# A change to a kernel

A Trainium2 kernel in Tile. Each change is traced through the code before it is run; then its result is given, and at the end why.

## The inputs

From the reference program:

~~~python
D_MODEL = 2048
BATCH = 1
SEQ = 256
DEPTH = 1
PLE_DIM = 256
D_FF = 5632
RET_HEADS = 8
RET_DK = 128
RET_DV = 256
RET_CHUNK = 128
RET_THETA = 10000.0
ATT_HEADS = 16
ATT_KV_HEADS = 4
ATT_DH = 64
WINDOW = 128
ATT_BLOCK = 128
ROPE_THETA = 500000.0
ROPE_DIMS = ATT_DH // 4
LN_EPS = 1e-5
GN_EPS = 1e-5
RET_QK = RET_HEADS * RET_DK
RET_V = RET_HEADS * RET_DV
ATT_Q = ATT_HEADS * ATT_DH
ATT_KV = ATT_KV_HEADS * ATT_DH
IN_SIZES = (RET_QK, RET_QK, RET_V, RET_V, ATT_Q, ATT_KV, ATT_KV, D_MODEL, D_MODEL)
D_IN = sum(IN_SIZES)
SPLIT_POINTS = tuple(int(v) for v in np.cumsum(IN_SIZES)[:-1])
kernel_name = "hybrid_retention_swa_sink_macaron_deepnorm"
_drawn_inputs = setup_inputs
def setup_inputs(seed: int = 0) -> dict:
    key = jax.random.key(seed)
    ks = jax.random.split(key, 20)
    f32 = jnp.float32
    beta = (8.0 * DEPTH) ** -0.25
    def nrm(k, shape, scale):
        return jax.random.normal(k, shape, f32) * scale
    x = jax.random.normal(ks[0], (BATCH, SEQ, D_MODEL), f32)
    p = jax.random.normal(ks[1], (DEPTH, BATCH, SEQ, PLE_DIM), f32)
    offset = jax.random.randint(ks[2], (BATCH, 1), 0, 4096, dtype=jnp.int32)
    positions = offset + jnp.arange(SEQ, dtype=jnp.int32)[None, :]
    ln_g = 1.0 + nrm(ks[3], (DEPTH, 4, D_MODEL), 0.02)
    ln_b = nrm(ks[4], (DEPTH, 4, D_MODEL), 0.02)
    w_ffn1_gu = nrm(ks[5], (DEPTH, D_MODEL, 2 * D_FF), D_MODEL ** -0.5)
    w_ffn1_down = nrm(ks[6], (DEPTH, D_FF, D_MODEL), beta * D_FF ** -0.5)
    w_in = nrm(ks[7], (DEPTH, D_MODEL, D_IN), D_MODEL ** -0.5)
    ret_gn_g = 1.0 + nrm(ks[8], (DEPTH, RET_V), 0.02)
    att_sinks = nrm(ks[9], (DEPTH, ATT_HEADS), 1.0)
    w_ret_out = nrm(ks[10], (DEPTH, RET_V, D_MODEL), RET_V ** -0.5)
    w_att_out = nrm(ks[11], (DEPTH, ATT_Q, D_MODEL), ATT_Q ** -0.5)
    w_mix_out = nrm(ks[12], (DEPTH, D_MODEL, D_MODEL), beta * D_MODEL ** -0.5)
    w_ffn2_gu = nrm(ks[13], (DEPTH, D_MODEL, 2 * D_FF), D_MODEL ** -0.5)
    w_ffn2_down = nrm(ks[14], (DEPTH, D_FF, D_MODEL), beta * D_FF ** -0.5)
    w_ple_gate = nrm(ks[15], (DEPTH, D_MODEL, D_MODEL), D_MODEL ** -0.5)
    w_ple_proj = nrm(ks[16], (DEPTH, PLE_DIM, D_MODEL), beta * PLE_DIM ** -0.5)
    return {"x": x, "p": p, "positions": positions, "ln_g": ln_g, "ln_b": ln_b,
            "w_ffn1_gu": w_ffn1_gu, "w_ffn1_down": w_ffn1_down, "w_in": w_in,
            "ret_gn_g": ret_gn_g, "att_sinks": att_sinks, "w_ret_out": w_ret_out,
            "w_att_out": w_att_out, "w_mix_out": w_mix_out, "w_ffn2_gu": w_ffn2_gu,
            "w_ffn2_down": w_ffn2_down, "w_ple_gate": w_ple_gate, "w_ple_proj": w_ple_proj}
def setup_inputs(seed=0):
    import zlib
    import numpy as np
    out = dict(_drawn_inputs(seed))
    spreads = {}
    factors = {}
    for name, (base, spread) in spreads.items():
        noise = np.random.default_rng([zlib.crc32(name.encode()), seed]).standard_normal(out[name].shape)
        drawn = base * np.exp(spread * noise) if base else spread * noise
        out[name] = __import__('jax').numpy.asarray(drawn.astype(out[name].dtype))
    for name, factor in factors.items():
        out[name] = (out[name] * factor).astype(out[name].dtype)
    return out
~~~

## The kernel

This version passes the check below. Parts that the changes do not touch are left out, as marked.

~~~python
from contextlib import ExitStack
import concourse.bass as bass
import concourse.tile as tile
from concourse import mybir
from concourse._compat import with_exitstack
from concourse.masks import make_identity
F32 = mybir.dt.float32
F32R = mybir.dt.float32r
I32 = mybir.dt.int32
U16 = mybir.dt.uint16
AF = mybir.ActivationFunctionType
ALU = mybir.AluOpType
PSUM = bass.MemoryType.PSUM
P = 128
S = 256
# ... lines 16 to 21 left out
LN_EPS = 1e-5
GN_EPS = 1e-5
KD = D // P
KF = FF // P
HELD_MIX = 4
FRONT = 6
WARM = 19
BUSY = 12, 2
FRONT_PAIRS = 3
HELD_PAIRS = 2, 3
# ... lines 32 to 36 left out
SEVEN_DOWN = (6, 7, 8, 9)
# ... lines 38 to 42 left out
def layer(ctx: ExitStack, tc: tile.TileContext, io):
    nc = tc.nc
    sync, act, dve, pool, pe = nc.sync, nc.scalar, nc.vector, nc.gpsimd, nc.tensor
    const = ctx.enter_context(tc.tile_pool(name="const", bufs=1))
    big = ctx.enter_context(tc.tile_pool(name="big", bufs=1))
    slots = ctx.enter_context(tc.tile_pool(name="slots", bufs=SLOTS))
    small = ctx.enter_context(tc.tile_pool(name="small", bufs=3))
    dram = ctx.enter_context(tc.tile_pool(name="dram", bufs=1, space=bass.MemoryType.DRAM))
    psum = ctx.enter_context(tc.tile_pool(name="psum", bufs=8, space=PSUM))
    def bank(name):
        return psum.tile([P, 512], F32, tag="ps", name=name)
    def banks(name):
        return [bank(name + str(j)) for j in range(2)]
    def slot(shape, dt, name):
        return slots.tile(shape, dt, tag="slot", name=name)
# ... lines 58 to 61 left out
        name, at = key[0], key[1:]
# ... lines 63 to 75 left out
        def __init__(self, key, pieces=1, queue=None):
# ... lines 77 to 188 left out
        for j, (key, _) in enumerate(items):
# ... lines 190 to 217 left out
    def fill(must=False):
        while True:
# ... lines 220 to 225 left out
            first = loaded[0] if loaded else plan[0] if plan else None
# ... lines 227 to 250 left out
    def take(key):
        if not ready:
            fill(True)
        u = ready.pop(0)
        assert u.key == key, (u.key, key)
        return u
    def done(u):
        room["used"] -= u.keeps
        fill()
    def slots_for_weights(n, ahead=45, far=90):
        room.update(slots=n, ahead=ahead, far=far)
# ... lines 262 to 266 left out
    def run_side(n=1):
        for _ in range(n):
            if side:
                side.pop(0)()
        if lazy and next(lazy[0], "end") == "end":
            lazy.pop(0)
# ... lines 273 to 302 left out
    def features_out(groups, n_k, rhs, before=None):
# ... lines 304 to 308 left out
    class Sum:
        def __init__(self, ap, n):
            self.ap, self.n, self.left = ap, n, n
        def add(self, left, right):
            (ah, al), (bh, bl) = left, right
            o = self.ap
            if len(bh.shape) == 3:
                o = o.rearrange("p (g n) -> p g n", g=2)
            first = self.left == self.n
            self.left -= 1
            pe.matmul(o, al, bh, start=first, stop=False)
            pe.matmul(o, ah, bh, start=False, stop=False)
            pe.matmul(o, ah, bl, start=False, stop=self.left == 0)
    def half_of(a, t):
        return tuple(x[:, t * P : (t + 1) * P] for x in a)
    def tokens_chunk(chunk, k0, lhs, sums, ts, kks=(0, 1)):
        for kk in kks:
            for t in ts:
                sums[t].add(half_of(lhs(k0 + kk), t), chunk.columns(kk))
    def tokens_out(key, n_k, lhs, ps, n=512, before=None):
        nk = 1024 // n
        sums = [Sum(ps[t][:, :n], n_k) for t in range(2)]
        for c in range(n_k // nk):
            if before is not None:
                before(c)
            u = take(key + (c,))
            tokens_chunk(u.chunk, c * nk, lhs, sums, (0, 1), range(nk))
            done(u)
            run_side()
    def block_units(units, keys):
        for kind, p in units:
            if kind in "PT":
                plan.extend((Transferred if kind == "T" and n else Single)(keys(n, p)) for n in range(2))
            else:
                plan.append((Seven if kind == "S" else Prepared)(keys(0, p), keys(1, p)))
    def block(name, units, keys, lhs, forms, sums, fold, before=None, extra=None):
# ... lines 345 to 347 left out
        for j, (kind, p) in enumerate(units):
# ... lines 349 to 362 left out
            steps = [
# ... lines 364 to 366 left out
            if p == sevens[-1]:
                steps = [steps[j] for j in (0, 3, 5, 4, 1, 2, 6)]
# ... lines 369 to 379 left out
        raw = slot([P, 8, P], F32, "sums")
# ... lines 381 to 394 left out
    def forms_of(parts, name):
        hi, lo = (slot([P, 8, P], F32R, name + w) for w in "hl")
        return seven_forms(whole(parts, name + "w"), hi, lo)
    def units_of(order, sevens, ahead=()):
        sevens, ahead = list(sevens), list(ahead)
        plain = [p for p in range(KD // 2) if p not in sevens + ahead]
        of = {"S": sevens, "D": ahead, "P": plain, "T": plain}
        return [(kind, of[kind].pop(0)) for kind in order]
    def block_sums(ps, units, n_k):
        s = sum(kind == "S" for kind, p in units)
        return [[Sum(ps[t][n], n_k - (2 * s if t and n else s)) for n in range(2)] for t in range(2)]
    def seven_common(p1, p6, p7, q5):
        e, w = slot([P, 2, 512], F32, "eve"), slot([P, 2, 512], F32, "evw")
        act.copy(e[:, 0], p1)
        dve.tensor_tensor(w[:, 0], e[:, 0], p6, ALU.add)
        dve.tensor_tensor(e[:, 1], w[:, 0], p7, ALU.add)
        dve.tensor_tensor(w[:, 0], q5, w[:, 0], ALU.subtract)
        dve.tensor_tensor(w[:, 1], q5, e[:, 1], ALU.subtract)
# ... lines 413 to 417 left out
    def plan_tokens(key, n_k, nk=2):
        for c in range(n_k // nk):
            plan.append(Single(key + (c,)))
    def paired_out(key, n_k, lhs, ps, before=None):
        sums = [Sum(ps[t], n_k) for t in range(2)]
        for c in range(n_k // 2):
            if before is not None and c % 2 == 0:
                before(c // 2)
            u = take(key + (c,))
            tokens_chunk(u.chunk, 2 * c, lhs, sums, (0, 1))
            done(u)
            run_side()
    def held_out(steps, lhs, sums, of_columns, first_done, between, calm=2):
        kept = []
        for j, (key, k0, n) in enumerate(steps):
            u = take(key)
            kept.append(u)
            tokens_chunk(u.chunk, k0, lhs, [sums[t][n] for t in range(2)], (0,))
            if calm:
                room["ahead"] -= u.time
                room["far"] -= u.time
                quiet(j >= len(steps) - calm)
            fill()
            run_side()
            of_columns(0, j)
        first_done()
        for j, (key, k0, n) in enumerate(steps):
            for kk in range(2):
                tokens_chunk(kept[j].chunk, k0, lhs, [sums[t][n] for t in range(2)], (1,), (kk,))
                between(2 * j + kk + 1)
            done(kept[j])
            of_columns(1, j)
    def rsqrt(dst, var, n, eps):
        v = small.tile([P, 2, n], F32, tag=f"nv{n}", name="nv")
# ... lines 452 to 455 left out
        s = small.tile([P, n], I32, tag=f"ns{n}", name="ns", bufs=2)
        dve.tensor_scalar(s, v[:, 0].bitcast(I32), 1, None, ALU.logical_shift_right)
        y = small.tile([P, n], I32, tag=f"ny{n}", name="ny", bufs=2)
        dve.tensor_scalar(y, s, -1.0, float(0x5F3759DF - 2**31), ALU.mult, ALU.add)
        def square(cur, w, name):
            b = small.tile([P, n], F32, tag=f"nb{n}", name=name)
# ... lines 462 to 469 left out
        q = small.tile([P, n], F32, tag=f"nq{n}", name="nq")
        dve.scalar_tensor_tensor(q, h, 10.0 / 3.0, h, ALU.subtract, ALU.mult)
        y1 = small.tile([P, n], F32, tag=f"nc{n}", name="ncur")
        dve.scalar_tensor_tensor(y1, q, 5.0, y0, ALU.add, ALU.mult)
        b = square(y1, v[:, 1], "nb")
        dve.scalar_tensor_tensor(dst, b, 3.0, y1, ALU.subtract, ALU.mult)
    def ln_vectors(i):
        out = []
        for name in ("ln_g", "ln_b"):
            for hf in range(2):
                v = slot([P, 1024], F32, f"{name}{i}_{hf}")
                sync.dma_start(
                    v, io[name][0, i : i + 1, hf * 1024 : (hf + 1) * 1024].broadcast_to([P, 1024])
                )
                out.append(v)
        return out[:2], out[2:]
    def ln_stats(stats, i, t, eps):
        mv = small.tile([P, 2], F32, tag="mv", name=f"mv{i}{t}")
        dve.bn_aggr(mv, stats.rearrange("p a b -> p (a b)"))
        rstd = small.tile([P, 1], F32, tag="rstd", name=f"rstd{i}{t}")
        rsqrt(rstd, mv[:, 1:2], 1, eps)
        return mv, rstd
    def ln_stats_by_root(stats, i, t, eps, between):
        mv = small.tile([P, 2], F32, tag="mv", name=f"mv{i}{t}")
        dve.bn_aggr(mv, stats.rearrange("p a b -> p (a b)"))
        root = small.tile([P, 1], F32, tag="nq1", name="nroot")
        act.activation(root, mv[:, 1:2], AF.Sqrt, bias=roots[eps], scale=4.0)
        v = small.tile([P, 1], F32, tag="nb1", name="nv")
        dve.tensor_scalar(v, mv[:, 1:2], eps, -4.0, ALU.add, ALU.mult)
        between(mv)
        cur = small.tile([P, 1], F32, tag="nc1", name="ncur")
        dve.reciprocal(cur, root)
        b = small.tile([P, 1], F32, tag="nh1", name="nb")
        dve.tensor_scalar(b, cur, cur, v, ALU.mult, ALU.mult)
        rstd = small.tile([P, 1], F32, tag="rstd", name=f"rstd{i}{t}")
# ... lines 505 to 508 left out
    def ln_center(y, t, mv, g, k0, nk):
        x = y[k0 // 4][:, t, k0 % 4 * P : (k0 % 4 + nk) * P]
        at = slice(k0 % 8 * P, (k0 % 8 + nk) * P)
        dve.scalar_tensor_tensor(x, x, mv[:, 0:1], g[k0 // 8][:, at], ALU.subtract, ALU.mult)
    def ln_scale(y, t, rstd, b, k0, nk):
        x = y[k0 // 4][:, t, k0 % 4 * P : (k0 % 4 + nk) * P]
        at = slice(k0 % 8 * P, (k0 % 8 + nk) * P)
# ... lines 516 to 519 left out
    def ln_turn(y, t, i, new, k0, nk, keep=None):
        ps = bank(f"lnps{i}{t}{k0}").rearrange("p (a b) -> p a b", a=4)[:, :nk]
        for j in range(nk):
            k = k0 + j
            pe.transpose(ps[:, j, :], y[k // 4][:, t, k % 4 * P : (k % 4 + 1) * P], ident)
        if keep is not None:
            full = keep[:, k0 % 4 : k0 % 4 + nk, t * P : (t + 1) * P]
            act.copy(full, ps)
            ps = full
        dst = new[:, k0 : k0 + nk, :]
        split(dst[:, :, t * P : (t + 1) * P], dst[:, :, S + t * P : S + (t + 1) * P], ps)
    class Norm:
# ... lines 532 to 555 left out
        def more(self, t, c):
            ln_normal(self.y, t, *self.mvr[t], *self.vectors, 4 * c, 4)
        def turn(self, t, c):
            args = self.y, t, self.i, self.new
            if c < 3 and (t, c + 1) != self.put_off:
                self.more(t, c + 1)
# ... lines 562 to 567 left out
        def follow(self, n, events):
            while events and events[0][0] == n:
                what = events.pop(0)[1]
                if what == "sums":
                    self.normal(1)
                elif what == "make":
                    make_next()
                elif what == "more":
# ... lines 576 to 581 stand in the diff
        def run(self, steps, lhs, events, blks=(), calm=2):
            self.vectors = vectors.pop()
            table_of(AF.Sqrt)
            self.new = big.tile([P, KD, 512], F32R, tag="ht", name=f"ht{self.i}")
            per = len(steps) // len(self.cols)
            self.turned, events = [], list(events)
            def of_columns(t, j):
                if (j + 1) % per == 0 and (t or j + 1 < len(steps)):
                    if t:
                        self.behind.append(j // per)
                    else:
                        self.columns(t, j // per)
            held_out(steps, lhs, self.sums, of_columns, lambda: self.normal(0), lambda n: self.follow(n, events), calm)
# ... lines 595 to 600 stand in the diff
                    sync.dma_start(self.away[c], self.y[c])
        def first(self, steps, lhs, sums, events):
            kept, events = [], list(events)
            for j, (key, k0, n) in enumerate(steps):
                u = take(key)
                kept.append(u)
                tokens_chunk(u.chunk, k0, lhs, [sums[t][n] for t in range(2)], (0,))
                fill()
                self.follow(j + 1, events)
            for j, (key, k0, n) in enumerate(steps):
# ... lines 611 to 617 stand in the diff
        for t in range(2):
            dve.bn_stats(stats[:, t, col, :], y[col][:, t])
    def load_columns(src, col, name):
        v = slot([P, 2, 512], F32, f"{name}{col}")
        sync.dma_start(v, src[col])
        return v
    pp = {}
    p_raws, p_parts, vectors = [], [], []
    def load_for_norm(i):
        vectors.append(ln_vectors(i))
# ... lines 628 to 635 left out
    def put_by(blks, between):
        pt = p_parts.pop()
        lhs = lambda k: (pt[:, k, :S], pt[:, k, S:])
        done_blks = []
        for j, blk in enumerate(blks):
            u = take(("w_pp", blk, 0))
            ps = banks(f"pp{blk}")
            sums = [Sum(b, 2) for b in ps]
            for t in range(2):
                tokens_chunk(u.chunk, 0, lhs, sums, (t,))
                if t:
                    done(u)
                between(2 * j + t + 1)
            done_blks.append((blk, ps))
        for blk, ps in done_blks:
            v = slot([P, 2, 512], F32, f"pps{blk}")
            for t in range(2):
                act.copy(v[:, t], ps[t])
            pp[blk] = dram.tile([P, 2, 512], F32, name=f"ppd{blk}")
            sync.dma_start(pp[blk], v)
    ident = const.tile([P, P], F32, name="ident")
    make_identity(nc, ident)
# ... lines 658 to 666 left out
    ht = big.tile([P, KD, 512], F32R, tag="ht", name="xt")
# ... lines 668 to 676 left out
    def rotary_table(nm):
# ... lines 678 to 689 left out
        dve.tensor_scalar(n, n, MAGIC, None, ALU.subtract)
        dve.tensor_scalar(na, n, 1.0 / 2048.0, MAGIC, ALU.mult, ALU.add)
        dve.tensor_scalar(na, na, MAGIC, 2048.0, ALU.subtract, ALU.mult)
        dve.tensor_tensor(nb, n, na, ALU.subtract)
# ... lines 694 to 711 left out
    def gu_units(name, j):
        if j == 0:
            return [("P", p) for p in range(KD // 2)]
        if name == "f2" and j in AHEAD:
            if j > 4:
                return units_of("PSDSSDSP", SEVEN, AHEAD[j])
            return units_of(*(("PPSDSDSP", SEVEN[:3]) if j % 2 else ("PPSSDSSP", SEVEN)), AHEAD[j])
        return units_of("PTSSTSST" if j >= LATE[name] else "PTSSPSST", SEVEN)
    def gu_keys(name, j):
        return lambda n, p: (name + "_gu", j, n, p)
    def down_units(n_held):
        first = [("P", p) for p in range(2 * SEVEN_DOWN[0])]
# ... lines 724 to 729 left out
        while sevens or plain:
            for kind, of in (("S", sevens), ("P", plain)):
                if of:
                    first.append((kind, of.pop(0)))
# ... lines 734 to 739 left out
        return first, second + [("P", p) for p in rest[:-n_held]], rest[-n_held:]
    def down_keys(name, b):
        return lambda n, p: (name + "_down", 2 * b + n, p)
    def plan_ffn(name):
        for j in range(KF // 4):
            block_units(gu_units(name, j), gu_keys(name, j))
        first, second, held = down_units(HELD_PAIRS[name == "f2"])
        block_units(first, down_keys(name, 0))
        block_units(second, down_keys(name, 1))
        plan.extend(Single(down_keys(name, 1)(n, p)) for n in range(2) for p in held)
    def along(n, job):
        while len(side) <= n:
            side.append(idle)
        at = side[n]
        side[n] = job if at is idle else lambda: (at(), job())
    def words_of(x, name):
        n = x.shape[1]
        parts = slot([P, 2, n], U16, name + "w")
        words = x.bitcast(U16).rearrange("p (n w) -> p w n", w=2)
        for w in range(2):
            act.copy(parts[:, w], words[:, w])
        return parts
    def turn_words(parts, name):
        n = 2 * parts.shape[2] // P
        turns = slot([P, n, P], U16, name + "t")
        sync.dma_start_transpose(turns, parts.rearrange("p w n -> p (w n)"))
        return turns
    def join_words(raw, turns):
        words = raw.bitcast(U16).rearrange("p k (t n w) -> p w k t n", t=2, w=2)
        turns = turns.rearrange("p (w t k) n -> p w k t n", w=2, t=2)
        for w in range(2):
            act.copy(words[:, w], turns[:, w])
    def ffn(name, i, ht, norm, keep, residual, keepers, away):
        if i == 0:
            slots_for_weights(9)
        rhs = lambda k: (ht[:, k, :S], ht[:, k, S:])
        raws = []
        made = {}
        def forms(p):
            return made[p // 2](p % 2)
        def turned(j, v):
            parts = words_of(v.rearrange("p t n -> p (t n)"), f"{name}{j}")
            later(3, lambda: turn(j, parts))
        def turn(j, parts):
            turns = turn_words(parts, f"{name}{j}")
            later(4, lambda: join(j, turns))
        def join(j, turns):
            raw = slot([P, 4, S], F32, f"{name}a{j}")
            raws.append(raw)
            join_words(raw, turns)
        acts = {}
        def convert(g):
            hi, lo = (slot([P, 4, S], F32R, f"{name}a{w}{g}") for w in "hl")
            act.copy(hi, raws[g])
            along(0, lambda: dve.tensor_tensor(lo, raws[g], hi, ALU.subtract))
            acts[g] = hi, lo
        for j in range(KF // 4):
            extra = seven_banks(f"{name}{j}") if j and j % 2 == 0 else None
            pg, pu = banks(f"{name}g{j}"), banks(f"{name}u{j}")
            units = gu_units(name, j)
            n_of = {(0, 0): KD, (0, 1): KD, (1, 0): KD, (1, 1): KD}
            for kind, p in units:
                if kind not in "PT":
                    for at in ((0, 0), (0, 1), (1, 0)):
                        n_of[at] -= 1
                    n_of[1, 1] -= 2
            sums = [[Sum((pg, pu)[n][t], n_of[t, n]) for n in range(2)] for t in range(2)]
            got = []
            if norm is not None and j == 0:
# ... lines 809 to 815 stand in the diff
                u += offset
                if j == 0 and norm is None and u % 2 == 0:
                    first_chunk(u // 2)
                    if u == 6:
                        slots_for_weights(24)
                    if u == 2:
                        load_constants()
                if j == 0 and u == 7:
                    for g in sorted({p // 2 for p in SEVEN}):
                        hi, lo = (slot([P, 8, P], F32R, f"{name}f{w}{g}") for w in "hl")
                        made[g] = seven_forms(keep[g], hi, lo)
                    if name == "f2":
                        g = AHEAD[1][0] // 2
                        made[g] = forms_of([ht[:, 4 * g : 4 * g + 4, :]], f"{name}f{g}")
                if name == "f2" and j in AHEAD and u == 0:
                    slots_for_weights(AHEAD_SLOTS - j)
                if j == KF // 4 - 1 and u in (4, 6):
                    convert(u // 2 - 2)
            block(f"{name}{j}", units, gu_keys(name, j), rhs, forms, sums, lambda *a: got.extend(seven_common(*a)), before, extra)
            if got:
                g, v = got
                for x, ps in ((g, pg), (v, pu)):
# ... lines 838 to 840 left out
                later(1, lambda g=g, v=v: dve.tensor_tensor(v, g, v, ALU.mult))
            else:
                v = slot([P, 2, 512], F32, f"{name}v{j}")
                for t in range(2):
                    act.activation(v[:, t], pg[t], AF.Silu)
                for t in range(2):
                    dve.tensor_tensor(v[:, t], v[:, t], pu[t], ALU.mult)
            later(3, lambda j=j, v=v: turned(j, v))
        stats = small.tile([P, 2, 4, 6], F32, tag="stats", name=name + "st", bufs=1)
        def others(n, ahead=45):
            slots_for_weights(SLOTS - 4 - n - (2 if lazy else 0), ahead, max(90, ahead + 12))
        lhs = lambda k: tuple(a[:, k % 4, :] for a in acts[k // 4])
        y = {}
        space = big.tile([P, 2 * len(SEVEN_DOWN), 8, P], F32R, tag="ht", name=name + "forms")
        made = {}
        first, second, held = down_units(HELD_PAIRS[name == "f2"])
        n_of = {}
        for b, units in enumerate((first, second + [("P", p) for p in held])):
# ... lines 859 to 866 left out
        def before_unit(u):
# ... lines 868 to 871 left out
            if u % 2 == 0:
                if 2 <= u < 2 + 2 * len(SEVEN_DOWN):
                    at = u // 2 - 1
                    made[SEVEN_DOWN[at]] = seven_forms(raws[SEVEN_DOWN[at]], space[:, 2 * at], space[:, 2 * at + 1])
                if g < KF // 4:
                    convert(g)
            if u in (11, 12):
                y[u - 11] = load_columns(residual, u - 11, name + "y")
        pn = [banks(f"{name}d{n}") for n in range(2)]
        sums = [[Sum(pn[n][t], n_of[0][t, n]) for n in range(2)] for t in range(2)]
        block(f"{name}d0", first, down_keys(name, 0), lhs, forms, sums, fold(0), before_unit)
# ... lines 883 to 889 left out
        for at, (kind, p) in enumerate(second + [("P", p) for p in held]):
            last[p // 2] = at
        def before_unit(u):
            others(2 * sum(at >= u for at in last.values()) + (4 if u < 12 else 9), 45 if u < len(second) - 5 else last_ahead)
            if u in (11, 12):
                y[u - 9] = load_columns(residual, u - 9, name + "y")
# ... lines 896 to 900 left out
        pt_ = [banks(f"{name}e{t}") for t in range(2)]
        sums = [[Sum(pt_[t][n], n_of[1][t, n]) for n in range(2)] for t in range(2)]
        block(f"{name}d1", second, down_keys(name, 1), lhs, forms, sums, fold(1), before_unit)
        slots_for_weights(27, last_ahead, last_ahead + 24)
        steps = [(down_keys(name, 1)(n, p), 2 * p, n) for n in range(2) for p in held]
        def combine(sl, p):
            dve.tensor_tensor(sl, sl, p, ALU.add)
        norm = Norm((2, 3), sums, combine, y, stats, i, 4 * LN_EPS, keepers, away, (0, 3))
        if i < 2:
            events = ((8, (0, 0)), (10, (0, 1)), (11, (0, 2)), (12, "make"), (12, "make"), (12, "sums"))
            norm.run(steps, lhs, events, (0, 1), 4)
        else:
            norm.run(steps, lhs, ((9, (0, 0)), (11, (0, 1))))
        return norm
    def joined(ps, name, dst=None):
        lo = half(name + "lo")
        v = half(name + "v") if dst is None else dst
        for f in range(2):
            act.copy(lo[:, f], ps[f][:, S:])
# ... lines 920 to 922 left out
        q = joined(ps, name)
        qs = half(name + "sh")
        dve.stream_shuffle(qs, q, shuffle)
        c, s = (v[:, None, :].broadcast_to([P, 2, S]) for v in (cos, sin))
        dve.tensor_tensor(q, q, c, ALU.mult)
        dve.tensor_tensor(qs, qs, s, ALU.mult)
        dve.tensor_tensor(dst, q, qs, ALU.add)
    SH_R = [(i + 16) % 32 for i in range(32)]
# ... lines 931 to 943 stand in the diff
        for grp in range(8, 16, 2):
            plan_tokens(("w_in_f2", grp), KD)
        plan_tokens(("w_av",), KD, nk=4)
        for grp in (20, 16, 17, 18, 19):
            plan_features([("w_in_f", grp)], KD)
        for grp in range(21, 29, 2):
            plan_tokens(("w_in_f2", grp), KD)
        for b in range(2):
            block_units(GATE_UNITS, gate_keys(b))
        for j in range(0, 8, 2):
            plan_tokens(("w_att2", j), KD // 2)
        for b in range(2):
            block_units(RET_UNITS, ret_keys(b))
        for blk in range(4):
            plan_tokens(("w_mix", blk), KD)
    def later(n, job):
        for j in range(n):
            if len(side) <= j:
                side.append(idle)
        side.insert(n, job)
    def mixers(ht, norm, residual, keepers, away):
        cos_r, sin_r = trig["r"]
        rhs = lambda k: (ht[:, k, :S], ht[:, k, S:])
        both_halves = lambda k: ht[:, k, :]
# ... lines 968 to 972 left out
        made = {}
        forms = lambda p: made[p // 2](p % 2)
        def mixer_block(name, units, keys, lhs):
            ps = [banks(name + w) for w in "ab"]
            got = []
            block(name, units, keys, lhs, forms, block_sums(ps, units, KD), lambda *a: got.extend(seven_common(*a)))
            for n in range(2):
                for t in range(2):
                    dve.tensor_tensor(got[n][:, t], got[n][:, t], ps[t][n], ALU.add)
            return got
        def values(blk, ps):
            hi, lo = (slot([P, 2, 512], F32R, f"rv{w}{blk}") for w in "hl")
            if isinstance(ps, list):
                for t in range(2):
                    split(hi[:, t], lo[:, t], ps[t])
# ... lines 988 to 1012 stand in the diff
        made.clear()
        slots_for_weights(14)
        lazy.append(rotary_table("a"))
        lazy.append(sums_ahead(ahead[0:2], 2, 2))
        for j in range(4):
            bank(f"pass{j}")
        rq[:] = [slot([P, 4, S], F32, f"rq{j}") for j in range(2)]
        rk[:] = [slot([P, 4, S], F32, f"rk{j}") for j in range(2)]
        for grp in range(8):
            ps = banks(f"rqk{grp}")
# ... lines 1023 to 1049 left out
        def ret2(h):
            def f():
# ... lines 1052 to 1062 left out
                st = small.tile([P, 2, 6], F32, tag="gst", name=f"gst{h}")
                mv = small.tile([P, 2, 2], F32, tag="gmv", name=f"gmv{h}")
# ... lines 1065 to 1069 left out
        def ret2b(h):
            def f():
                ps, mv = keep.pop(("m", h))
                rs = small.tile([P, 2], F32, tag="grs", name=f"grs{h}")
                rsqrt(rs, mv[:, :, 1], 2, GN_EPS)
                o = half(f"ron{h}")
                for t in range(2):
                    dve.tensor_scalar(
                        o[:, t], ps[:, t, :DV], mv[:, t, 0:1], rs[:, t : t + 1], ALU.subtract, ALU.mult
# ... lines 1079 to 1086 left out
        def ret3(h):
            def f():
                parts = slot([P, 2, 1024], U16, f"rw{h}")
                for e in range(2):
                    o = keep.pop(("o", h + e)).rearrange("p t n -> p (t n)").bitcast(U16)
                    words = o.rearrange("p (n w) -> p w n", w=2)
                    for w in range(2):
                        act.copy(parts[:, w, 512 * e : 512 * e + 512], words[:, w])
                along(3, lambda: ret3b(h, parts))
            return f
        def ret3b(h, parts):
            turns = turn_words(parts, f"r{h}").rearrange("p (w h t e) n -> p h w e t n", w=2, h=2, t=2)
            raw = slot([P, 2, 2, S], F32, f"rraw{h}")
            def join(e):
                words = raw[:, e].bitcast(U16).rearrange("p e (t n w) -> p w e t n", t=2, w=2)
                for w in range(2):
                    act.copy(words[:, w], turns[:, e, w])
            along(4, lambda: join(0))
            along(5, lambda: (join(1), ret3c(h, raw[:, 0])))
            along(6, lambda: ret3c(h + 1, raw[:, 1]))
        def ret3c(h, x):
            ret_t[h] = slot([P, 2, 512], F32R, f"rett{h}")
            for e in range(2):
# ... lines 1110 to 1112 left out
                dve.scalar_tensor_tensor(lo, x[:, e], gk, hi, ALU.mult, ALU.subtract)
        both = lambda a, b: lambda: (a(), b())
        def two_heads(h, at=0):
            steps = (
# ... lines 1117 to 1119 left out
            for j, step in enumerate(steps):
                along(at + j, step)
        two_heads(0)
        lazy.append(sums_ahead(ahead[2:5], 2, 3))
        for h in range(0, HR, 2):
            ps = banks(f"rg{h}")
# ... lines 1126 to 1132 left out
            along(0, ret2c(h))
            along(1, ret2c(h + 1))
            along(2, ret3(h))
# ... lines 1136 to 1139 left out
        ps = banks("av")
        tokens_out(("w_av",), KD, rhs, ps, n=256)
        for t in range(2):
            dve.tensor_copy(akv[:, 2 + t, :], ps[t][:, :S])
        def attention_features(grp):
            j = grp - 16
            ps = banks(f"aqk{j}")
# ... lines 1147 to 1151 left out
        assert not side
        att_t = []
        def att1(m):
            def f():
                c = m // 4
                q, k = aq[c][:, m % 4, :], akv[:, c, :]
                ps = banks(f"as{m}")
# ... lines 1159 to 1163 left out
                mx = small.tile([P, 2, 2], F32, tag="amx", name=f"amx{m}")
# ... lines 1165 to 1171 left out
                nm = small.tile([P, 2, 2], F32, tag="anm", name=f"anm{m}")
                dve.tensor_scalar(nm, mx, -1.0, None, ALU.mult)
                es = small.tile([P, 2, 2], F32, tag="aes", name=f"aes{m}")
                dve.tensor_tensor(es, skb, mx, ALU.subtract)
                keep["a", m] = s, nm, es
            return f
        def att1b(m):
            def f():
                s, nm, es = keep["a", m]
                act.activation(es, es, AF.Exp)
                sm = small.tile([P, 2, 2], F32, tag="asm", name=f"asm{m}")
# ... lines 1183 to 1210 left out
        def att2c(m):
            def f():
                turns = keep.pop(("t", m)).rearrange("p (w k) n -> p w (k n)", w=2)
# ... lines 1214 to 1219 left out
        def att3(m):
            def f():
# ... lines 1222 to 1233 left out
                for e in range(2):
                    r = slice(e * DH, (e + 1) * DH)
                    act.copy(d[r, :S], ps[e][r, :S])
                    dve.tensor_tensor(d[r, S:], ps[e][r, :S], d[r, :S], ALU.subtract)
            return f
        at = [[] for _ in range(40)]
        for m in range(8):
            for j, part in ((0, att1), (1, att1b), (2, att1c), (4, att2), (6, att2b), (9, att2c), (11, att3)):
                at[4 * m + j].append(part(m))
# ... lines 1243 to 1245 left out
        slots_for_weights(14)
        lazy.append(sums_ahead(ahead[5:7], 0, 2))
        sig = []
        for j in range(4):
            if j == 3:
                slots_for_weights(18)
            def before(c, j=j):
                if c == 0 and j >= 2:
                    g = j - 2
                    made[g] = forms_of([ht[:, 4 * g : 4 * g + 4, :]], f"gaf{g}")
            ps = banks(f"gt{j}")
            paired_out(("w_in_f2", 21 + 2 * j), KD, rhs, ps, before)
            sig.append(slot([P, 2, 512], F32, f"sig{j}"))
            for t in range(2):
                act.copy(sig[-1][:, t], ps[t])
        assert not side
        slots_for_weights(22)
# ... lines 1263 to 1269 left out
        def turned(v, kk):
# ... lines 1271 to 1273 left out
            for j in range(2):
                for t in range(2):
                    pe.transpose(ps[:, j, t * P : (t + 1) * P], v[:, t, (kk + j) * P : (kk + j + 1) * P], ident)
            split(mt[:, :, :S], mt[:, :, S:], ps)
        def by_words(n):
            parts = words_of(sig[n].rearrange("p t n -> p (t n)"), f"mx{n}")
            along(3, lambda: by_turns(n, parts))
        def by_turns(n, parts):
            turns = turn_words(parts, f"mx{n}")
            raw = slot([P, 4, S], F32, f"mxraw{n}")
            along(4, lambda: join_words(raw, turns))
            along(5, lambda: [mixed(raw[:, e : e + 2]) for e in (0, 2)])
# ... lines 1286 to 1289 left out
        slots_for_weights(14)
        lazy.append(sums_ahead(ahead[7:8], 0, 2))
        for j in range(4):
            v = sig[4 + j]
            act.activation(v, v, AF.Sigmoid)
            pa = banks(f"ma{j}")
# ... lines 1296 to 1298 left out
            if j == 1:
                made[0] = forms_of(ret_t[:2], "mrf")
                slots_for_weights(20)
        for b in range(2):
# ... lines 1303 to 1309 left out
            if b == 0:
                for n in range(2):
                    along(1 + n, lambda n=n: by_words(n))
                continue
            side.append(idle)
            side.extend(lambda v=v, kk=kk: turned(v, kk) for v in sig[2 * b : 2 * b + 2] for kk in (0, 2))
        stats = small.tile([P, 2, 4, 6], F32, tag="stats", name="mixst", bufs=1)
        def combine(sl, p):
            dve.scalar_tensor_tensor(sl, sl, ALPHA, p, ALU.mult, ALU.add)
        lhs = lambda k: of_pairs(mix_t, k)
        slots_for_weights(16)
        lazy.append(sums_ahead(ahead[8:], 3, 2))
        for blk in range(3):
            if blk == 2:
                load_for_norm(1)
            ps = banks(f"mo{blk}")
            y[blk] = load_columns(residual, blk, "mixy")
            tokens_out(("w_mix", blk), KD, lhs, ps)
# ... lines 1328 to 1330 left out
        y[3] = load_columns(residual, 3, "mixy")
        ps = banks("mo3")
        sums = [[Sum(ps[t], KD)] for t in range(2)]
        make_for_norm()
        first = KD // 2 - HELD_MIX
        slots_for_weights(26, 112, 160)
        for c in range(first):
            u = take(("w_mix", 3, c))
            tokens_chunk(u.chunk, 2 * c, lhs, [sums[t][0] for t in range(2)], (0, 1))
            done(u)
            run_side()
        steps = [(("w_mix", 3, c), 2 * c, 0) for c in range(first, KD // 2)]
        norm = Norm((3,), sums, combine, y, stats, 1, LN_EPS, keepers, away, (0, 2))
        norm.run(steps, lhs, ((8, (0, 0)), (10, (0, 1)), (10, "sums"), (11, "make"), (12, "make")), (2, 3), 4)
        return norm
    def embedding(ht, norm, y):
        stats = small.tile([P, 2, 4, 6], F32, tag="stats", name="plst", bufs=1)
        def finish(blk, ps, sg, t, pieces=1):
            sl = y[blk][:, t]
            n = 512 // pieces
            for at in (slice(j * n, j * n + n) for j in range(pieces)):
                act.activation(sg[:, t, at], ps[:, at], AF.Sigmoid)
            for at in (slice(j * n, j * n + n) for j in range(pieces)):
                dve.tensor_tensor(sg[:, t, at], sg[:, t, at], pp[blk][:, t, at], ALU.mult)
            dve.scalar_tensor_tensor(sl, sl, ALPHA, sg[:, t], ALU.mult, ALU.add)
            dve.bn_stats(stats[:, t, blk, :], sl)
# ... lines 1357 to 1361 left out
        def rows_of_vectors():
            for c0, n in ((0, 1024), (1024, 512)):
                raw = slot([P, n], F32, f"lnraw{c0}")
                pool.memset(raw[:96], 0.0)
                for j, name in enumerate(("ln_b", "ln_g")):
# ... lines 1367 to 1369 left out
                act.copy(v[:96], raw[:96])
                dve.tensor_tensor(v[32:64], raw[32:64], v[32:64], ALU.subtract)
                for c in range(n // 512):
                    vectors_by_row[(c0 + 512 * c) // 512] = v[:66, 512 * c : 512 * c + 512]
        def scale(blk):
            sl = y[blk][:, 1]
            dve.tensor_tensor(sl, sl, g[blk // 2][:, blk % 2 * 512 : blk % 2 * 512 + 512], ALU.mult)
            v = slot([P, 2, 512], F32R, f"yg{blk}")
            split(v[:, 0], v[:, 1], sl)
            scaled[blk] = v
        def last_half():
            ps = {blk: bank(f"pln{blk}") for blk in range(3)}
            for blk in range(3):
                for e in range(2):
                    pe.matmul(ps[blk], ident_r, scaled[blk][:, e], start=e == 0, stop=False)
            spare = bank("plw")
            def busy(n):
                for _ in range(n):
                    pe.matmul(spare, ident_r, scaled[0][:, 0], start=True, stop=True)
            busy(BUSY[0])
            finish(3, pgs[1], sg, 1, 2)
            mv, rstd = ln_stats_by_root(stats[:, 1], 3, 1, LN_EPS, lambda mv: None)
            sm = two_rows.rearrange("p (a b) -> p a b", b=32)
# ... lines 1393 to 1398 left out
            pe.transpose(pt[:96, :P], two_rows, ident)
            busy(BUSY[1])
            st = small.tile([96, P], F32R, tag="plnst", bufs=1, name="plnst")
            act.copy(st, pt[:96, :P])
            last, at = y[3][:, 1], slice(512, 1024)
            out = io["out"][0, P : 2 * P]
            dve.scalar_tensor_tensor(last, last, mv[:, 0:1], g[1][:, at], ALU.subtract, ALU.mult)
            dve.tensor_tensor(st[64:96], pt[64:96, :P], st[64:96], ALU.subtract)
# ... lines 1407 to 1409 left out
                piece = last[:, c : c + 256]
                dve.scalar_tensor_tensor(piece, piece, rstd, b[1][:, 512 + c : 768 + c], ALU.mult, ALU.add)
                sync.dma_start(out[:, 1536 + c : 1792 + c], piece)
            for blk in range(3):
                sl = y[blk][:, 1]
                if blk != 1:
                    act.mul(sl, ps[blk], rstd)
                else:
# ... lines 1418 to 1462 stand in the diff
                first_half(*ln_stats(stats[:, 0], 3, 0, LN_EPS))
            steps = [(key + (c,), 2 * c, 0) for c in range(KD // 2)]
            held_out(steps, lhs, [[s] for s in sums], lambda t, j: None, first_done, lambda n: None, 0)
            last_half()
    def first_chunk(c):
        if c == 0:
            load_x_chunk(0)
            fill()
# ... lines 1471 to 1473 left out
    def load_x_chunk(c):
        raw = slot([P, 4, S], F32, f"xraw{c}")
# ... lines 1476 to 1480 left out
        parts = [slice(0, 1), slice(1, 2), slice(2, 4)]
        for at in parts:
            sync.dma_start(raw[:, at], io["xT"][c][:, at])
        for queue in (act, sync):
            u = plan.pop(0)
            u.load(pieces=2, queue=queue)
            u.chunk.make_hi()
            room["used"] += u.keeps
            ready.append(u)
        first, second = (u.chunk for u in ready)
        split_x(c, parts[0])
        first.make_part(first.parts[0])
        split_x(c, parts[1])
        first.make_part(first.parts[1])
        for at in second.parts:
            second.make_part(at)
        split_x(c, parts[2])
    def split_x(c, at):
        to = ht[:, 4 * c : 4 * c + 4, :][:, at]
        split(to[:, :, :S], to[:, :, S:], x_parts[c][:, at])
    def warm_up():
        ps = bank("warm")
        for _ in range(WARM):
            pe.transpose(ps[:, :P], ident, ident)
    with tc.manual_schedule():
        dve.memset(warm, 0.0)
        for eps, v in roots.items():
            dve.memset(v, 4.0 * eps)
        act.activation(warm, warm, AF.Silu)
        plan_ffn("f1")
        plan.extend(Single(("w_pp", blk, 0)) for blk in range(2))
# ... lines 1512 to 1518 stand in the diff
        norm = ffn("f1", 0, ht, None, x_parts, x_columns, (), rows[0])
        norm = mixers(norm.new, norm, rows[0], kept, rows[1])
        norm = ffn("f2", 2, norm.new, norm, norm.keep, rows[1], (), None)
        embedding(norm.new, norm, norm.y)
        assert not (plan or loaded or ready or side or lazy) and not room["used"]
def kernel(**inputs):
    import numpy as np
    import concourse.bacc as bacc
# ... lines 1527 to 1571 left out
    arrays = {
# ... lines 1573 to 1589 left out
        "w_rv": by_tokens(rv),
# ... lines 1591 to 1594 left out
        "w_pg": by_tokens(a["w_ple_gate"][0]),
# ... lines 1596 to 1608 left out
~~~

## The check

Each version is built for the chip and then run in the instruction-level simulator with its race detector on. The run must end, and the outputs must be finite and agree with the reference within bounds. A version can fail by a data race, a semaphore race, a deadlock, NaN or inf, wrong values, a read of memory that it has not written, or a refusal by the build. The simulator fills memory that was never written with NaN and refuses most reads of bytes that still belong to an earlier tile. Tile gives a tile its slot at its first write; tiles of one tag take their slots in the order in which the code first writes them, while other ready work may be reordered; a deadlock over slots is found when the kernel is built.

## Change 1, to the kernel above

~~~diff
--- before.py
+++ after.py
@@ -576,6 +576,8 @@
                     self.more(*self.put_off)
                 elif what == "go":
                     quiet(False)
+                elif what == "part":
+                    self.part()
                 else:
                     self.turned.append(what)
                     self.turn(*what)
@@ -595,6 +597,17 @@
             if blks:
                 put_by(blks, lambda n: self.follow(2 * len(steps) + n, events))
             assert not events
+        def part(self):
+            parts = words_of(self.y[3].rearrange("p t n -> p (t n)"), f"ln{self.i}")
+            along(0, lambda: self.go_over(parts))
+        def go_over(self, parts):
+            turns = turn_words(parts, f"ln{self.i}")
+            along(2, lambda: self.join(turns))
+        def join(self, turns):
+            raw = slot([P, 4, S], F32, f"lnraw{self.i}")
+            join_words(raw, turns)
+            act.copy(self.new[:, 12:, :S], raw)
+            along(0, lambda: dve.tensor_tensor(self.new[:, 12:, S:], raw, self.new[:, 12:, :S], ALU.subtract))
         def put_away(self):
             if self.away is not None:
                 for c in range(4):
@@ -611,7 +624,7 @@
                 tokens_chunk(kept[j].chunk, k0, lhs, [sums[t][n] for t in range(2)], (1,))
                 done(kept[j])
                 self.follow(len(steps) + j + 1, events)
-            assert not events and len(set(self.turned)) == 8
+            assert not events and len(set(self.turned)) == 6
             self.put_away()
             table_of(AF.Silu if self.i < 2 else AF.Sigmoid)
     def block_stats(stats, y, col):
@@ -809,7 +822,7 @@
                 front, units = units[:FRONT_PAIRS], units[FRONT_PAIRS:]
                 steps = [(gu_keys(name, 0)(n, p), 2 * p, n) for _, p in front for n in range(2)]
                 norm.first(steps, rhs, sums, (
-                    (3, (1, 0)), (5, "more"), (5, (1, 1)), (7, (0, 2)), (8, (1, 2)), (9, (0, 3)), (10, (1, 3)), (10, "go"),
+                    (3, (1, 0)), (5, "more"), (5, (1, 1)), (7, (0, 2)), (8, (1, 2)), (9, "part"), (10, "go"),
                 ))
                 slots_for_weights(24)
             def before(u, j=j, offset=KD // 2 - len(units)):
@@ -931,13 +944,13 @@
     SH_A = [i + 8 if i < 8 else i - 8 if i < 16 else i for i in range(32)]
     GATE_UNITS = units_of("PPSSPSSP", (0, 1, 2, 3))
     RET_UNITS = units_of("PPPSPSPP", (0, 1))
-    VALUE_UNITS = units_of("PSPSSPSP", (0, 1, 2, 3))
+    VALUE_UNITS = units_of("PPSSPSSP", (0, 1, 2, 3))
     gate_keys = lambda b: lambda n, p: ("w_in_f2", 29 + 4 * b + 2 * n, p)
     value_keys = lambda n, p: ("w_rv", 1 + n, p)
+    outer_keys = lambda n, p: ("w_rv", 3 * n, p)
     ret_keys = lambda b: lambda n, p: ("w_ret2", 4 * b + 2 * n, p)
     def plan_mixers():
-        plan_tokens(("w_rv", 0), KD)
-        plan_tokens(("w_rv", 3), KD)
+        block_units([("P", p) for p in range(KD // 2)], outer_keys)
         block_units(VALUE_UNITS, value_keys)
         for grp in range(8):
             plan_features([("w_in_f", grp)], KD)
@@ -988,25 +1001,24 @@
             else:
                 split(hi, lo, ps)
             rv[blk] = hi, lo
-        ps = banks("rv0")
-        sums = [[Sum(ps[t], KD)] for t in range(2)]
-        norm.first([(("w_rv", 0, c), 2 * c, 0) for c in range(FRONT)], rhs, sums, (
-            (5, (1, 0)), (6, (1, 1)), (8, (1, 2)), (8, "more"), (9, (1, 3)), (10, (0, 3)), (10, "go"),
+        ps = [banks("rv0"), banks("rv3")]
+        sums = [[Sum(ps[n][t], KD) for n in range(2)] for t in range(2)]
+        norm.first([(outer_keys(n, p), 2 * p, n) for p in range(FRONT_PAIRS) for n in range(2)], rhs, sums, (
+            (5, (1, 0)), (6, (1, 1)), (8, (1, 2)), (8, "more"), (9, "part"), (10, "go"),
         ))
         slots_for_weights(24)
-        for c in range(FRONT, KD // 2):
-            u = take(("w_rv", 0, c))
-            tokens_chunk(u.chunk, 2 * c, rhs, [sums[t][0] for t in range(2)], (0, 1))
-            done(u)
-        values(0, ps)
+        for p in range(FRONT_PAIRS, KD // 2):
+            if p in (4, 6):
+                g = p // 2 - 2
+                made[g] = forms_of([ht[:, 4 * g : 4 * g + 4, :]], f"rvf{g}")
+            for n in range(2):
+                u = take(outer_keys(n, p))
+                tokens_chunk(u.chunk, 2 * p, rhs, [sums[t][n] for t in range(2)], (0, 1))
+                done(u)
+                run_side()
+        for n in range(2):
+            values(3 * n, ps[n])
         ahead = [(gu_keys("f2", j)(0, p), gu_keys("f2", j)(1, p)) for j in AHEAD for p in AHEAD[j]]
-        ps = banks("rv3")
-        def before(c):
-            if c in (2, 4):
-                g = c // 2 - 1
-                made[g] = forms_of([ht[:, 4 * g : 4 * g + 4, :]], f"rvf{g}")
-        tokens_out(("w_rv", 3), KD, rhs, ps, before=before)
-        values(3, ps)
         slots_for_weights(22)
         for n, v in enumerate(mixer_block("rvs", VALUE_UNITS, value_keys, rhs)):
             values(1 + n, v)
@@ -1418,45 +1430,47 @@
                     dve.tensor_scalar(sl, ps[blk], rstd, None, ALU.mult)
                 sync.dma_start(out[:, blk * 512 : blk * 512 + 512], sl)
         lhs = lambda k: (ht[:, k, :S], ht[:, k, S:])
-        for blk in range(4):
+        for j in range(4):
+            pp[j] = load_columns(pp, j, "ppr")
+        pair = [banks(f"pg{blk}") for blk in range(2)]
+        sums = [[Sum(pair[n][t], KD) for n in range(2)] for t in range(2)]
+        steps = [(("w_pg", n, p), 2 * p, n) for p in range(FRONT_PAIRS) for n in range(2)]
+        norm.first(steps, lhs, sums, (
+            (1, (0, 2)), (1, "sums"), (5, (1, 0)), (6, (1, 1)), (7, (1, 2)), (7, "more"), (8, "part"), (10, "go"),
+        ))
+        slots_for_weights(24)
+        for p in range(FRONT_PAIRS, KD // 2):
+            for n in range(2):
+                u = take(("w_pg", n, p))
+                tokens_chunk(u.chunk, 2 * p, lhs, [sums[t][n] for t in range(2)], (0, 1))
+                done(u)
+                run_side()
+        sgs = [slot([P, 2, 512], F32, f"sg{blk}") for blk in range(2)]
+        for at, (blk, t) in enumerate(((0, 0), (1, 0), (0, 1), (1, 1))):
+            along(at, lambda blk=blk, t=t: finish(blk, pair[blk][t], sgs[blk], t))
+        run_side()
+        g, b = ln_vectors(3)
+        two_rows = small.tile([P, 96], F32, tag="plnm", bufs=1, name="plnm")
+        pool.memset(two_rows, 0.0)
+        ident_r = small.tile([P, P], F32R, tag="identr", bufs=1, name="identr")
+        act.copy(ident_r, ident)
+        along(4, rows_of_vectors)
+        along(5, lambda: scale(0))
+        along(7, lambda: scale(1))
+        for blk in range(2, 4):
             pgs = banks(f"pg{blk}")
             sums = [Sum(b, KD) for b in pgs]
             sg = slot([P, 2, 512], F32, f"sg{blk}")
             key = ("w_pg", blk)
-            if blk == 0:
-                for j in range(4):
-                    pp[j] = load_columns(pp, j, "ppr")
-                steps = [(key + (c,), 2 * c, 0) for c in range(FRONT)]
-                norm.first(steps, lhs, [[s] for s in sums], (
-                    (1, (0, 2)), (1, "sums"), (5, (1, 0)), (6, (1, 1)), (7, (1, 2)), (7, "more"), (8, (1, 3)),
-                    (9, (0, 3)), (10, "go"),
-                ))
-                slots_for_weights(24)
-                for c in range(FRONT, KD // 2):
-                    u = take(key + (c,))
-                    tokens_chunk(u.chunk, 2 * c, lhs, sums, (0, 1))
-                    done(u)
-            elif blk < 3:
+            if blk < 3:
                 for c in range(KD // 2):
                     u = take(key + (c,))
                     tokens_chunk(u.chunk, 2 * c, lhs, sums, (0, 1))
                     done(u)
                     run_side()
-            if blk < 3:
                 finish(blk, pgs[0], sg, 0)
                 later(1, lambda blk=blk, pgs=pgs, sg=sg: finish(blk, pgs[1], sg, 1))
-                if blk == 0:
-                    g, b = ln_vectors(3)
-                    two_rows = small.tile([P, 96], F32, tag="plnm", bufs=1, name="plnm")
-                    pool.memset(two_rows, 0.0)
-                    ident_r = small.tile([P, P], F32R, tag="identr", bufs=1, name="identr")
-                    act.copy(ident_r, ident)
-                if blk == 1:
-                    later(3, rows_of_vectors)
-                    later(4, lambda: scale(0))
-                    later(6, lambda: scale(1))
-                if blk == 2:
-                    later(6, lambda: scale(2))
+                later(6, lambda: scale(2))
                 continue
             def first_done():
                 finish(3, pgs[0], sg, 0)
@@ -1512,7 +1526,8 @@
         plan_mixers()
         plan.extend(Single(("w_pp", blk, 0)) for blk in range(2, 4))
         plan_ffn("f2")
-        for blk in range(4):
+        block_units([("P", p) for p in range(KD // 2)], lambda n, p: ("w_pg", n, p))
+        for blk in range(2, 4):
             plan_tokens(("w_pg", blk), KD)
         kept = sorted({p // 2 for p in SEVEN})
         warm_up()
~~~

### Trace

1. The hunks, in order.
 - `follow`: new event `"part"`.
 - `Norm`: new `part`, `go_over` and `join`. They use three "slot" tiles, one transposing DMA on `sync`, and writes to `self.new[:, 12:]`.
 - `first`: the count of distinct turns goes from 8 to 6.
 - f2 events: `(0,3)` and `(1,3)` are replaced by `(9, "part")`.
 - Plans: `outer_keys` interleaves w_rv 0 and 3, and `VALUE_UNITS` is reordered.
 - `mixers`: rv0 and rv3 are accumulated together in four banks, and the forms are made at p = 4 and 6.
 - `embedding`: pg0 and pg1 are accumulated together, with new side positions. The last plan is interleaved to match.

2. Shapes of the new path. `y[3]` is [P,2,512] F32, so x has 1024 columns and `parts` is [P,2,1024] U16, 4 KiB. In `turn_words`, n = 2*2048/128... here `parts.shape[2]` is 1024, so n = 16 and `turns` is [P,16,128] U16, 4 KiB. `raw` is [P,4,256] F32, 4 KiB. Other tiles of tag "slot" already have [P,2,512] F32, so the slot does not grow. Dtype is 2-byte, the partition count is 128 and the destination is SBUF, which meets the Trainium skill's conditions on these three for the transposing DMA (DMA: Bandwidth & Descriptors).

3. Does the order of the blocks give the right features? Column index of `y[3]` is t*512 + k*128 + f. The flattened words are w, t, k, f, which makes turn number (w t k). `join_words` reads `"p (w t k) n -> p w k t n"` with w=2, t=2, so k=4. It writes `raw` as k, (t n), w. Result: feature f of chunk 12+k on partition f, tokens t*128+n. `self.new[:, 12:, :S]` is [P,4,256] and matches. The high part is the rounding copy and the low part is `raw` minus it. Both halves of the operand are therefore written in full.

4. Is every part of `y[3]` normalised before `words_of` reads it? `turn(t,2)` calls `more(t,3)` unless that equals `put_off`.
 - mixers (put off (0,3)): (0,2) ran earlier, `(8,(1,2))` gives more(1,3), `(8,"more")` gives more(0,3), and part is at 9.
 - f2 (put off (0,2)): 5 "more" does (0,2), 7 gives (0,3), 8 gives (1,3), and part is at 9.
 - embedding (put off (0,3)): 7 gives (1,3), then "more" does (0,3), and part is at 8.
 All six cases precede the copy in the code, and Tile orders the read behind the in-place writes.

5. The turn assertion. Events before mixers: (0,0),(0,1),(0,2). With (1,0),(1,1),(1,2) that is 6. f2: (0,0),(0,1) from `norm.run`, then (1,0),(1,1),(0,2),(1,2), 6. Embedding: (0,0),(0,1) then (0,2),(1,0),(1,1),(1,2), 6. The event lists end at 10, within the 12 steps of `first`, so `not events` holds.

6. When is `new[:, 12:]` written against pairs 6 and 7, which read it? `first` calls no `run_side`. In mixers the loop starts at p=3. Run 1 (p3,n0) does go_over, and `along(2)` then leaves two idles and join. Run 2 (p3,n1) and run 3 (p4,n0) come before join. Run 4 (p4,n1) does join and adds the low part at 0. Run 5 (p5,n0) writes the low part. p=6 reads k=12 afterwards. The embedding loop has the same calls and the same trips.

7. In f2 the calls lie in `block`, whose lines are left out. One call a unit would put join after unit 6's reads. Can that be the rate? The printed ret loop bears on it. `by_words(0)` is at run 2 of the b=1 block, its turns at run 6, and `join_words` at run 11. `mixed` is at run 12, and for n=1 at run 13. `tokens_out(("w_mix",0))` reads `mix_t` from k=0 in its first chunk, before its first `run_side`. So the b=1 block must make at least 12 or 13 calls. "PPPSPSPP" has 6*2+2 = 14 takes, which fits a call per take, and eight units do not. For f2 units 3 to 7 that gives the timing of step 6: the low part is done in unit 5, before unit 6 and before the forms at u=7.

8. Does anyone read `keep[3]`, which only the removed c=3 turns could fill? `keep[g]` is read for g in `{p // 2 for p in SEVEN}`. The value of `SEVEN` is left out. It has four pairs by "PPSSDSSP", and nothing printed puts pair 6 or 7 in it. This remains a hidden constant.

9. Keys. `block_units` with "P" emits n=0 then n=1 for each p. The `first` steps run p outside, n inside for p 0..2, then p 3..7: the same order, ("w_rv",3n,p) and ("w_pg",n,p). `assert u.key == key` holds. VALUE_UNITS still has four S and four P, so the `block_sums` counts are unchanged. Forms g=0 and g=1 are made at p=4 and 6 from chunks 0..7, which were turned during `first`.

10. PSUM. Mixers holds four sums plus one turning bank at a time. Embedding at event 1: `pt_[1]` not yet fully folded takes at most 2, pair 4, turn 1, which is 7 of 8. Each Sum owns its bank and its first matmul has `start`, so interleaving groups clears no other group's written-bits. This meets the rule that `first_mm` clears a whole bank × quadrant (the Trainium skill, PSUM). Later pg2 needs 2 banks beside at most 3 pair banks still unread.

11. Embedding's side list. Positions 0..3 hold finish(0,0),(1,0),(0,1),(1,1). One is run, leaving 3. rows goes to 4, scale(0) to 5, scale(1) to 7. pg2's eight runs consume exactly 0..7: finish(0,1) and (1,1) at 1 and 2 precede both scales. Then finish(2,1) at 1 and scale(2) at 6 fit pg3's eight runs. The final `assert not side` holds, and `pgs`, `sg`, `g`, `b` are all bound before use.

12. Two transposing streams? `sync.dma_start_transpose` is the only printed issuer. Every transposition therefore stays on one descriptor stream, and the rule on concurrent streams is met.

13. Slots. part, turns and raw add at most three 4 KiB tiles, short-lived, while six normal vectors' users end at the same point. `sgs` adds one tile over before. `SLOTS` is left out, so the total cannot be formed. Each extra tile's readers wait only on earlier work, and no cycle shows.

14. Weighing. No printed line gives a certain fault. The riskiest access is the read of `ht` chunks 12..15 by pairs 6 and 7. It is closed by `along(2, ...)` with two calls a pair, finishing in pair 5. What remains open is the hidden `SEVEN`, the call rate in `block`, and slot room. The forecast is that the version passes.

Verdict before the run: it passes the check (chance of passing: 77 in 100).

### Result

The version passed the check. It also gave the right result on a Trainium2 chip.

## Why change 1 passed

A near version read memory that it had not written, or went out of bounds:

~~~text
RuntimeError: Attempt to read data for sbuf tensor ht0_5937 (id: 1201) accessed memory that's potentially conflicting with
  - f1forms_4095 (line 867, id: 823)
~~~

From that version to this one:

~~~diff
--- before.py
+++ after.py
@@ -603,10 +603,10 @@
         def go_over(self, parts):
             turns = turn_words(parts, f"ln{self.i}")
-            along(3, lambda: self.join(turns))
+            along(2, lambda: self.join(turns))
         def join(self, turns):
             raw = slot([P, 4, S], F32, f"lnraw{self.i}")
             join_words(raw, turns)
             act.copy(self.new[:, 12:, :S], raw)
-            along(1, lambda: dve.tensor_tensor(self.new[:, 12:, S:], raw, self.new[:, 12:, :S], ALU.subtract))
+            along(0, lambda: dve.tensor_tensor(self.new[:, 12:, S:], raw, self.new[:, 12:, :S], ALU.subtract))
         def put_away(self):
             if self.away is not None:
~~~

The risky place is `new[:, 12:]` in the mixers. Pair 6 is the first reader of chunk 12, through `lhs(k0 + kk)`, and each `run_side()` comes after its unit's matmuls.

The loop makes two calls a pair from p=3. Run 1 (p3, n0) does `go_over`. With `along(2, ...)`, runs 2 and 3 come before `join`, and run 4 (p4, n1) does `join`, which writes the high half. With `along(0, ...)`, run 5 (p5, n0) writes the low half. Both are in the code before run 6 and before pair 6.

In the near version, `along(3, ...)` moves `join` to run 5, and `along(1, ...)` makes run 6 idle. Run 7 then writes the low half, but only after the matmuls of (p6, n0) have read `[:, 12, S:]`. That region of `ht0` was still unwritten, and its bytes belonged to an earlier tile of tag "ht", `f1forms`. The message names those two tiles; that the read is this low-half operand is likely, since it does not give the columns.

The deciding rule is that a dependency reaches only a write that the code has already issued. It comes from the code's order and from the simulator's refusal to read bytes of an earlier tile. The chip run passed for this version; the near version on a chip is not run.

The trace in hindsight. The forecast was right. Step 6 decided it: join at run 4 and the low half at run 5 recount correctly, and it singled out the access that the near version breaks.

Step 2 is false in "n = 2*2048/128": the code gives 2*1024//128 = 16, the value used afterwards. Step 13 is false in "six normal vectors": `ln_vectors` makes two of `ln_g` and two of `ln_b`, four. Step 9 is half false in "turned during `first`": the first token half of chunks 0..7 was turned in `norm.run`, by the events (0,0) and (0,1), and only the second half in `first`; both still precede the forms.

Step 7 rested on the left-out body of `block`; its rate of one call per take is an inference from the mixing loop. Step 8 rested on the hidden `SEVEN`, and step 13 on the hidden `SLOTS`. The pass shows that neither the `keep` doubt nor slot room breaks this build, and that f2's chunks 12 to 15 are ready in time.

To carry over. When a write is moved into a queue of deferred jobs, count the queue's calls, idles included, from the first job to the last write. Check that each half of the operand is issued before the first unit that reads it, remembering whether the call comes before or after that unit's matmuls.
